# A change to a kernel

A Trainium2 kernel in Tile for eight cores. Each change is traced through the code before it is run; then its result is given, and at the end why.

## The inputs

From the reference program:

~~~python
D_MODEL = 2048
BATCH = 1
SEQ = 512
DEPTH = 1
POOL_WINDOWS = (2, 4, 8, 16)
POOL_GROUPS = 4
POOL_GROUP_DIM = D_MODEL // 16
POOL_WIDTH = POOL_GROUPS * POOL_GROUP_DIM
GDN_HEAD_DIM = 128
GDN_HEADS = (3 * D_MODEL // 8) // GDN_HEAD_DIM
GDN_WIDTH = GDN_HEADS * GDN_HEAD_DIM
GDN_CONV = 4
GDN_CHUNK = 64
LRU_BLOCK_DIM = 128
LRU_WIDTH = D_MODEL - POOL_WIDTH - GDN_WIDTH
LRU_BLOCKS = LRU_WIDTH // LRU_BLOCK_DIM
LRU_CONV = 4
LRU_C = 8.0
IN_SIZES = (POOL_WIDTH, GDN_WIDTH, GDN_WIDTH, GDN_WIDTH, GDN_WIDTH, GDN_HEADS, GDN_HEADS, LRU_WIDTH, LRU_WIDTH)
IN_COLS = POOL_WIDTH + 4 * GDN_WIDTH + 2 * GDN_HEADS + 2 * LRU_WIDTH
D_FF = 3 * D_MODEL
FFN_CONV = 3
EPS = 1e-6
kernel_name = 'hymba_pool_gdn_rglru_convffn'
~~~

The reference program's inputs, by name, type and shape, before any split over the cores:

~~~text
x: bfloat16 [1, 512, 2048]
norm1_w: bfloat16 [1, 2048]
w_in: bfloat16 [1, 2048, 5132]
pool_w: bfloat16 [1, 4, 128, 128]
pool_b: bfloat16 [1, 4, 128]
pool_scale: bfloat16 [1, 512]
gdn_conv_w: bfloat16 [1, 4, 2304]
gdn_a_log: bfloat16 [1, 6]
gdn_dt_bias: bfloat16 [1, 6]
gdn_norm_w: bfloat16 [1, 128]
lru_conv_w: bfloat16 [1, 4, 768]
lru_conv_b: bfloat16 [1, 768]
lru_wa: bfloat16 [1, 6, 128, 128]
lru_ba: bfloat16 [1, 768]
lru_wx: bfloat16 [1, 6, 128, 128]
lru_bx: bfloat16 [1, 768]
lru_lambda: bfloat16 [1, 768]
w_out: bfloat16 [1, 2048, 2048]
norm2_w: bfloat16 [1, 2048]
ffn_up: bfloat16 [1, 2048, 12288]
ffn_conv_w: bfloat16 [1, 3, 6144]
ffn_down: bfloat16 [1, 6144, 2048]
final_norm_w: bfloat16 [2048]
~~~

## The kernel

This version passes the check below. Parts that the changes do not touch are left out, as marked.

~~~python
import numpy as np
import ml_dtypes
from concourse import mybir
import concourse.bass as bass
from concourse.mybir import AluOpType as A, ActivationFunctionType as F
BF = mybir.dt.bfloat16
F32 = mybir.dt.float32
GROUPS = [list(range(8))]
ALL8 = ("core_a", "core_b", "hbm")
LEVELS = (1, 2, 4, 8, 16, 32, 64)
EPS = 1e-6
def input_shard_spec():
    return {
        "x": (None, ALL8, None),
        "w_out": (None, None, ALL8),
        "ffn_down": (None, ALL8, None),
        "ffn_conv_w": (None, None, ALL8),
    }
def const_tables():
    p = np.arange(128)[:, None]
    q = np.arange(128)[None, :]
    ident = (p == q)
    cb1 = np.stack([ident, p <= q], 1).astype(ml_dtypes.bfloat16)
    masks = []
    for b in LEVELS:
# ... lines 26 to 39 left out
    for h in range(6):
        absel[h, h, 0] = 1
        absel[6 + h, h, 1] = 1
    band = np.zeros((8, 128, 3, 256))
    for c in range(8):
        w, base, t0 = (2, 4, 8, 16)[c % 4], 192 * (c // 4), 256 * (c // 4)
        for t in range(t0, t0 + 256):
            for s in range(max(0, t - w + 1), t + 1):
                band[c, (s - base) % 128, (s - base) // 128, t - t0] += 1.0 / min(t + 1, w)
            band[c, (t - base) % 128, (t - base) // 128, t - t0] -= 1
    return dict(cb1=cb1, cb2=cb2, sel=sel.astype(ml_dtypes.bfloat16), m16=m16, absel=absel,
                band=band.astype(ml_dtypes.bfloat16))
def kernel(tc, ins, outs):
    nc = tc.nc
    out = outs[0][0]
    V, S, G, T = nc.vector, nc.scalar, nc.gpsimd, nc.tensor
    dma = nc.sync.dma_start
    tabs = {k: nc.inline_tensor(v, name="tab_" + k) for k, v in const_tables().items()}
    pid = nc.sync.partition_id()
    h6 = pid % 6
    p4 = pid % 4
    thalf = nc.tensor.partition_id() // 4
    vpid = nc.vector.partition_id()
    vhalf = vpid // 4
    win = ins["w_in"][0].rearrange("(k p) f -> p k f", p=128)
    up = ins["ffn_up"][0].rearrange("(k p) f -> p k f", p=128)
    with (
        tc.sbuf_pool(name="keep", bufs=1) as keep,
        tc.psum_pool(name="ps", bufs=1) as pp,
        tc.manual_schedule(engines={mybir.EngineType.Activation, mybir.EngineType.SP, mybir.EngineType.PE, mybir.EngineType.DVE}),
    ):
        cnt = [0]
        def bank(i, dtype=F32, shape=None):
            cnt[0] += 1
            if shape is None:
                shape = [128, 512] if dtype == F32 else [128, 1024]
            return pp.tile(shape, dtype, name="bk%d_%d" % (i, cnt[0]), tag="bank%d" % i)
        rot = [0]
        def mm(dtype=F32, shape=None, at=None):
            rot[0] = (rot[0] + 1) % 4 if at is None else at
            return bank(rot[0], dtype, shape)
        fixed = {"k": 1, "xr": 2, "q": 1, "v": 3, "gr": 2, "z": 1}
        cfixed = {"k": 3, "xr": 0, "q": 1, "v": 3}
        kt = lambda shape, dtype, name: keep.tile(shape, dtype, name=name, tag=name)
        cb1 = kt([128, 2, 128], BF, "cb1")
        ident, trib = cb1[:, 0, :], cb1[:, 1, :]
        ones = kt([128, 128], BF, "ones")[:]
        onesf = kt([128, 128], F32, "onesf")[:]
        sel = kt([128, 4, 64], BF, "sel")
        m16 = kt([64, 64], F32, "m16")
        absel = kt([12, 2], F32, "absel")
# ... lines 91 to 95 left out
        PA = kt([128, 16], F32, "PA")
        PT = kt([128, 25], F32, "PT")
        y2_all = kt([128, 16, 512], BF, "y2_all")
        yl_all = y2_all[:, 0:8]
        yp_all = y2_all[:, 8:12].rearrange("p a f -> p (a f)").rearrange("p (r t) -> p r t", r=8)
        n2r = kt([2, 128], BF, "n2r")
        yg_all = kt([128, 8, 512], BF, "yg_all")
# ... lines 103 to 106 left out
        wout = kt([128, 16, 256], BF, "wout")
        upw = [[kt([128, 16, 256], BF, "upw%d_%d" % (gv, i)) if i < 1 else None for i in range(3)] for gv in range(2)]
        x1T = kt([128, 2, 512], BF, "x1T")
        early_cm = tc.sbuf_pool(name="early", bufs=1, reuse_waits="tile")
        early = early_cm.__enter__()
        shared = {"xt": "P0", "dua": "P0", "la": "P0", "ssr": "P0", "dla": "P1",
                  "m2": "P1", "sq": "P2", "tr": "P2", "nth": "P3", "wab": "P3",
                  "lnm": "P4", "lno": "P4", "lnt_k": "P4", "bi": "P5", "x1q": "P5", "yp": "tq",
                  "w_k": "W0", "w_gr": "W0", "w_xr": "W1", "w_z": "W1", "w_q": "W2", "w_pool": "W2",
                  "uT": "rk_k", "u": "sqt_k", "dT": "tv", "kkb": "dg2", "osq": "LB8", "th": "s_k", "tz": "skb", "tk": "kbT", "hh": "ti",
                  "ro": "UB2", "gz": "UB4", "ogt": "UB8", "x1s0": "LB1", "x1s1": "LB2", "ggr": "UB16", "mh": "LB4"}
        et = lambda shape, dtype, name: early.tile(shape, dtype, name=name, tag=shared.get(name, name))
        xt = et([128, 1024], BF, "xt")
        wab = et([128, 16, 12], BF, "wab")
        wb = {n: et([128, 16, 128], BF, "w_" + n) for n in ("q", "k", "v", "xr")}
        cb2 = et([128, 13, 128], BF, "cb2")
        band = et([128, 3, 256], BF, "band")
        poolw = et([128, 128], BF, "poolw")
        wawx = et([128, 2, 128], BF, "wawx")
        alog = et([128, 2], BF, "alog")
        hTm = [et([128, 4, 2, 64], BF, "hTm%d" % i) for i in range(2)]
        hT = [et([128, 8, 8, 64], BF, "hT%d" % i) for i in range(2)]
        ab_all = et([12, 8, 64], F32, "ab_all")
        rs = et([128, 8, 64], F32, "rs")
        xin = ins["x"][0]
        for h in range(2):
            dma(out=xt[64 * h:64 * h + 64, :], in_=xin[:, 1024 * h:1024 * h + 1024])
        S.dma_start(out=cb1[:], in_=tabs["cb1"][:, :, :])
        S.dma_start(out=n1r[:], in_=ins["norm1_w"][0].rearrange("(k p) -> k p", p=128))
        S.preload_act_table_set("natural_log_exp_and_others")
        c0 = 128 * h6
        dma(out=wab[:], in_=win[:, :, 3584:3596])
        dma(out=wb["k"][:], in_=win[:, :, bass.ds(1280 + 128 * h6, 128)])
        dma(out=prmA[0:12, :], in_=ins["gdn_conv_w"][0].rearrange("t (j h c) -> t j h c", j=3, c=128)[:, :, bass.ds(h6, 1), :].rearrange("t j a c -> (t j a) c"))
        dma(out=prmA[12:16, :], in_=ins["lru_conv_w"][0][:, bass.ds(c0, 128)])
        dma(out=absel[:], in_=tabs["absel"][:, bass.ds(h6, 1), :].rearrange("p a b -> p (a b)"))
        dma(out=alog[:, 0:1], in_=ins["gdn_a_log"][0:1, bass.ds(h6, 1)].partition_broadcast(128).rearrange("p a b -> p (a b)"))
        dma(out=alog[:, 1:2], in_=ins["gdn_dt_bias"][0:1, bass.ds(h6, 1)].partition_broadcast(128).rearrange("p a b -> p (a b)"))
        def load_up(gv, i, t):
            dma(out=t[:], in_=up[:, :, bass.ds(6144 * gv + 256 * i + 768 * pid, 256)])
        def load_w(name, src):
            wb[name] = et([128, 16, 128], BF, "w_" + name)
            dma(out=wb[name][:], in_=src)
        G.memset(onesf, 1.0)
        G.memset(ones, 1.0)
# ... lines 152 to 157 left out
        cc_cm = tc.collective(
            replica_groups=GROUPS,
            shared_outs=[hT[0][:], hT[1][:], rs[:], ab_all[:], xo[:], yl_all, yp_all, yg_all[:], x1_all[0][:], x1_all[1][:], ss_all[:]],
            sems=11)
        cc = cc_cm.__enter__()
        sems = iter(cc.sems)
        def bcast(dst, src, **kw):
            s = next(sems)
            inc = cc.remote_dma_broadcast_einops(dst, src, remote_sem=s, **kw)
            cc.wait_inc(s, inc, acquire=[dst])
# ... lines 168 to 198 left out
        V.tensor_tensor(abm[:], psab[0:12, 0:64], rso[0:12, :], A.mult)
        bcast(ab_all[:], abm[:], repeat="R p f -> S p R f")
        rsf = rs[:].rearrange("p r f -> p (r f)")
        V.tensor_copy(wb["xr"][0:1, 0, 0:1], abm[0:1, 0:1])
        dma(out=wb["xr"][:], in_=win[:, :, bass.ds(3596 + 128 * h6, 128)])
        dma(out=wb["q"][:], in_=win[:, :, bass.ds(512 + 128 * h6, 128)])
        for r, nm in ((1, "lru_conv_b"), (2, "lru_ba"), (3, "lru_bx"), (4, "lru_lambda")):
            dma(out=prmB[r:r + 1, :], in_=ins[nm][0:1, bass.ds(c0, 128)])
        dma(out=prmB[0:1, :], in_=ins["gdn_norm_w"][0:1, :])
        dma(out=prmB[5:6, :], in_=ins["pool_b"][0][bass.ds(p4, 1), :])
        dma(out=prmB[6:7, :], in_=ins["pool_scale"][0:1, bass.ds(128 * p4, 128)])
        dma(out=prmB[7:25, :], in_=ins["ffn_conv_w"][0].rearrange("t (m c) -> (t m) c", c=128))
        dma(out=cb2[:], in_=tabs["cb2"][:, :, :])
        dma(out=wb["v"][:], in_=win[:, :, bass.ds(2048 + 128 * h6, 128)])
        dma(out=wawx[:, 0, :], in_=ins["lru_wa"][0][bass.ds(h6, 1)].rearrange("a p c -> (a p) c"))
        dma(out=wawx[:, 1, :], in_=ins["lru_wx"][0][bass.ds(h6, 1)].rearrange("a p c -> (a p) c"))
        pprm = bank(5, BF)
        T.transpose(pprm[:, 0:16], prmA[:], ident[0:16, 0:16])
        V.tensor_copy(PA[:], pprm[:, 0:16])
        dg = et([128, 16, 128], BF, "dg")
        for j in (1, 0, 2):
            for t in range(4):
                V.tensor_scalar(dg[:, 4 * j + t, :], ident, PA[:, 3 * t + j:3 * t + j + 1], None, A.mult)
        for t in range(4):
            V.tensor_scalar(dg[:, 12 + t, :], ident, PA[:, 12 + t:13 + t], None, A.mult)
        col = lambda i: PT[:, i:i + 1]
        raw = {}
        for n in ("k", "q", "v", "xr"):
            raw[n] = et([128, 515], BF, "raw_" + n)
            G.memset(raw[n][:, 0:3], 0.0)
        pj = {}
        korder = [k for i in range(2) for k in range(16) if (k % 8) // 4 == i]
        def proj_part(n, a, b):
            if a == 0:
                pj[n] = mm(at=fixed.get(n))
            for i in range(a, b):
                k = korder[i]
                T.matmul(pj[n][:], lhsT=wb[n][:, k, :], rhs=hT[(k % 8) // 4][:, :, (k % 4) * 2 + k // 8, :], start=(i == 0), stop=(i == 15))
        def evac_raw(n):
            dst = raw[n][:, 3:515] if n in ("k", "q", "v", "xr") else raw[n][:]
            V.tensor_tensor(dst, pj[n][:], rsf, A.mult)
        pcv_ = {}
        def conv4(name, j):
            p = mm(at=cfixed[name])
            for t in range(4):
                T.matmul(p[:], lhsT=dg[:, 4 * j + t, :], rhs=raw[name][:, t:t + 512], start=(t == 0), stop=(t == 3))
            pcv_[name] = p
        units = []
        def xr_done():
            load_w("z", win[:, :, bass.ds(2816 + 128 * h6, 128)])
            dma(out=xr64[:], in_=xin.rearrange("r (s f) -> r s f", s=8))
        def q_done():
            load_w("pool", win[:, :, bass.ds(128 * p4, 128)])
            dma(out=band[:], in_=tabs["band"][bass.ds(pid, 1)].rearrange("a p b c -> (a p) b c"))
            dma(out=poolw[:], in_=ins["pool_w"][0][bass.ds(p4, 1)].rearrange("a p c -> (a p) c"))
            dma(out=wout[:], in_=ins["w_out"][0].rearrange("(k p) f -> p k f", p=128))
            dma(out=n2r[:], in_=ins["norm2_w"][0].rearrange("(k p) -> k p", p=128)[bass.ds(2 * pid, 2), :])
            dma(out=sel[:], in_=tabs["sel"][:, :, :])
            dma(out=m16[:], in_=tabs["m16"][0:64, :])
            for gv in range(2):
                load_up(gv, 0, upw[gv][0])
        xc = et([128, 512], BF, "xc")
        gr = et([128, 512], BF, "gr")
        gw = et([128, 512], F32, "gw")
        zz = et([128, 512], BF, "zz")
        raw["gr"], raw["z"] = gr, zz
        uT = et([128, 320], BF, "uT")
        pg2 = {}
        def gates():
            for i, n in enumerate(("r", "i")):
                pg2[n] = mm(at=2 if n == "r" else 0)
                T.matmul(pg2[n][:], lhsT=wawx[:, i, :], rhs=xc[:], start=True, stop=True)
        def pool_part(a, b):
            if a == 0:
                pj["pool"] = mm(at=0)
            for i in range(a, b):
                k = korder[i]
                T.matmul(pj["pool"][:, 0:320], lhsT=wb["pool"][:, k, :], rhs=hT[(k % 8) // 4][:, bass.ds(3 * thalf, 5), (k % 4) * 2 + k // 8, :],
                         start=(i == 0), stop=(i == 15))
        def conv_part(name, j, a, b):
            if a == 0:
                pcv_[name] = mm(at=cfixed[name])
            for t in range(a, b):
                T.matmul(pcv_[name][:], lhsT=dg[:, 4 * j + t, :], rhs=raw[name][:, t:t + 512], start=(t == 0), stop=(t == 3))
        U2 = lambda n, i, done=None: lambda: (proj_part(n, 2 * i, 2 * i + 2), done() if done and i == 7 else None)
        U8 = lambda n, done=None: [U2(n, i, done) for i in range(8)]
        C2 = lambda n, j: [lambda: conv_part(n, j, 0, 2), lambda: conv_part(n, j, 2, 4)]
        vv_, gg_, zz_ = U8("v"), U8("gr"), U8("z")
        cv_ = C2("v", 2)
        units += U8("xr", xr_done) + U8("q", q_done) + vv_[:2] + C2("xr", 3) + vv_[2:4] + [gates] + C2("q", 0) + vv_[4:] + gg_[:3]
        units += cv_ + gg_[3:] + zz_
        units += [lambda a=a: pool_part(a, a + 2) for a in range(0, 16, 2)]
        ui = [0]
        def fill(n):
            for _ in range(n):
                units[ui[0]]()
                ui[0] += 1
        proj_part("k", 0, 12)
        gs = et([128, 20, 4], F32, "gs")
        gb = et([128, 3, 4], BF, "gb")
        gcol = lambda i: gs[:, i, :]
        pab = bank(4)
        abf = ab_all[:].rearrange("p r f -> p (r f)")
        pabv = pab[:, 0:8].rearrange("p (n c) -> p n c", c=2)
        for n in range(4):
            T.matmul(pabv[:, n, :], lhsT=abf[:, 128 * n:128 * n + 128], rhs=absel[:], start=True, stop=True)
        proj_part("k", 12, 16)
        fill(2)
        load_w("gr", win[:, :, bass.ds(4364 + 128 * h6, 128)])
        al = et([128, 4], F32, "al")
        XA, XN, AB, E1, L1, SPL, GG, GC, GL, NB, EB, BE, EG, KBS, KDS, EGL, VBS, GH = range(18)
# ... lines 310 to 315 left out
        V.tensor_scalar(al[:, 3:4], al[:, 2:3], -1.0, None, A.mult)
        evac_raw("k")
        S.activation(gcol(E1), gcol(AB), F.Exp, scale=-1.0)
        S.activation(gcol(EB), gcol(NB), F.Exp)
        S.activation(gcol(L1), gcol(E1), F.Ln, bias=one1)
        S.preload_act_table_set("exp_and_others")
        V.scalar_tensor_tensor(gcol(SPL), gcol(XA), 0.0, gcol(L1), A.max, A.add)
        V.tensor_scalar(gcol(GG), gcol(SPL), al[:, 3:4], None, A.mult)
# ... lines 324 to 340 left out
        for n in range(4):
            T.matmul(pbr[:, 128 * n:128 * n + 128], lhsT=gb[:, 2, n:n + 1].to_broadcast([128, 128]), rhs=ident, start=True, stop=True)
        V.tensor_copy(gs[:, GC:GC + 2, :], pg[:, 0:8].rearrange("p (a b) -> p a b", a=2))
        fill(1)
        tk = et([128, 512], BF, "tk")
        sk = et([128, 512], BF, "s_k")
        S.activation(tk[:], pcv_["k"][:], F.Tanh, scale=0.5)
        S.preload_act_table_set("natural_log_exp_and_others")
        V.scalar_tensor_tensor(sk[:], tk[:], 1.0, pcv_["k"][:], A.add, A.mult)
        def l2norm_a(n, src, bk):
            sqt = et([128, 512], BF, "sqt_" + n)
            V.tensor_tensor(sqt[:], src[:], src[:], A.mult)
            pss = bank(bk)
            T.matmul(pss[:], lhsT=ones, rhs=sqt[:], start=True, stop=True)
            return pss
        pssk = l2norm_a("k", sk, 4)
        dua = et([128, 4, 128], F32, "dua")
        dla = et([128, 4, 128], F32, "dla")
        skb = et([128, 512], BF, "skb")
        for n in range(4):
            V.tensor_scalar(dla[:, n, :], pgr[:, 128 * n:128 * n + 128], gs[:, GC, n:n + 1], 0.0, A.subtract, A.max)
        relu_u = lambda n: S.activation(dua[:, n, :], pgr[:, 128 * n:128 * n + 128], F.Relu, scale=-1.0, bias=gs[:, GC, n:n + 1])
        relu_u(0)
        relu_u(1)
        V.tensor_tensor(skb[:], sk[:], pbr[:], A.mult)
        fill(2)
        pprm2 = mm(BF, at=0)
        T.transpose(pprm2[:, 0:25], prmB[:], ident[0:25, 0:25])
        V.tensor_copy(PT[:], pprm2[:, 0:25])
        V.tensor_tensor(gcol(KDS), gcol(GL), gcol(GC), A.subtract)
        lp = et([128, 8], F32, "lp")
        hb = et([128, 4], F32, "hb")
        V.tensor_scalar(lp[:, 0:1], col(4), -1.0, None, A.mult)
        V.tensor_tensor(lp[:, 1:2], lp[:, 0:1], col(4), A.max)
        V.tensor_scalar(hb[:, 0:2], PT[:, 2:4], 0.5, None, A.mult)
        V.tensor_scalar(hb[:, 2:3], PT[:, 0:1], 0.5, None, A.mult)
        V.tensor_tensor(hb[:, 3:4], PT[:, 5:6], PT[:, 6:7], A.mult)
        DU = et([128, 4, 128], BF, "DU")
        DL = et([128, 4, 128], BF, "DL")
        DUi = et([128, 4, 128], BF, "DUi")
        eGr = et([128, 512], BF, "eGr")
        bc4 = lambda m: m.unsqueeze(1).to_broadcast([128, 4, 128])
        lnt = et([128, 512], F32, "lnt_k")
        rk = et([128, 512], BF, "rk_k")
        fill(2)
        S.activation(lnt[:], pssk[:], F.Ln, bias=eps4)
        S.activation(rk[:], lnt[:], F.Exp, scale=-0.5)
        kT = et([128, 512], BF, "n_k")
        kbT = et([128, 512], BF, "kbT")
        V.tensor_tensor(kT[:], sk[:], rk[:], A.mult)
        V.tensor_tensor(kbT[:], skb[:], rk[:], A.mult)
        S.activation(DL[:], dla[:], F.Exp, scale=-1.0)
        relu_u(2)
        relu_u(3)
        S.activation(DU[:], dua[:], F.Exp, scale=-1.0)
        pkkL, pkkU = bank(5), bank(4)
        for n in range(4):
            c = slice(128 * n, 128 * n + 128)
            T.matmul(pkkL[:, c], lhsT=kbT[:, c], rhs=kT[:, c], start=True, stop=True)
        for n in range(4):
            c = slice(128 * n, 128 * n + 128)
            T.matmul(pkkU[:, c], lhsT=kT[:, c], rhs=kbT[:, c], start=True, stop=True)
        kkb = et([128, 4, 128], BF, "kkb")
        S.activation(kkb[:], pkkU[:].rearrange("p (n t) -> p n t", n=4), F.Copy)
        pkt = bank(7, BF)
        for n in range(4):
            c = slice(128 * n, 128 * n + 128)
            T.transpose(pkt[:, c], kT[:, c], ident)
        UB, LB = {}, {}
        for b in LEVELS[:-1]:
            UB[b] = et([128, 4, 128], BF, "UB%d" % b)
            LB[b] = et([128, 4, 128], BF, "LB%d" % b)
        U = et([128, 4, 128], BF, "U")
        L = et([128, 4, 128], BF, "L")
        R = et([128, 4, 128], BF, "R")
        Rt = et([128, 4, 128], BF, "Rt")
        LB[64] = L
        def lblock(e, b):
            e.tensor_tensor(LB[b][:], L[:], bc4(cb2[:, 7 + LEVELS.index(b), :]), A.mult)
        def ublock(e, b):
            e.tensor_tensor(UB[b][:], U[:], bc4(cb2[:, LEVELS.index(b), :]), A.mult)
        V.tensor_tensor(L[:], pkkL[:].rearrange("p (n t) -> p n t", n=4), DL[:], A.mult)
        lblock(V, 1)
        V.tensor_tensor(Rt[:], bc4(ident), LB[1][:], A.subtract)
        V.tensor_tensor(U[:], kkb[:], DU[:], A.mult)
        ublock(V, 1)
        V.tensor_tensor(R[:], bc4(ident), UB[1][:], A.subtract)
        for b in (2, 4, 8, 16, 32):
            lblock(G, b)
# ... lines 430 to 432 left out
        ktok = et([128, 4, 128], BF, "ktok")
        S.activation(ktok[:], pkt[:, 0:512].rearrange("p (n t) -> p n t", n=4), F.Copy)
        S.activation(lp[:, 2:3], lp[:, 1:2], F.Exp, scale=-1.0)
        S.activation(lp[:, 3:4], lp[:, 2:3], F.Ln, bias=one1)
        S.activation(eGr[:], pgr[:], F.Exp)
        S.activation(gcol(EG), gcol(GC), F.Exp)
        S.activation(gcol(KDS), gcol(KDS), F.Exp)
        S.activation(gcol(EGL), gcol(GL), F.Exp)
        S.preload_act_table_set("exp_and_others")
        V.tensor_tensor(gcol(KBS), gcol(BE), gcol(EG), A.mult)
        V.tensor_scalar(gcol(VBS), gcol(BE), 0.5, None, A.mult)
        V.scalar_tensor_tensor(lp[:, 4:5], lp[:, 0:1], 0.0, lp[:, 3:4], A.max, A.add)
        V.tensor_scalar(lp[:, 5:6], lp[:, 4:5], -4.0, None, A.mult)
        V.tensor_scalar(lp[:, 6:7], lp[:, 4:5], 4.0, None, A.mult)
        kv = et([128, 4, 256], BF, "kv")
        kd = et([128, 4, 128], BF, "kd")
        egI = et([128, 4, 128], BF, "egI")
        pb3 = lambda i: gs[:, i, :].unsqueeze(2).to_broadcast([128, 4, 128])
        fill(9)
        def inv_level(b, f1, f2, a1=None, d1=None, mid=None, d2=None):
            last = b == 64
            rows = R[:].rearrange("p n (j two b) -> p n j two b", two=2, b=b)
            rowst = Rt[:].rearrange("p n (j two b) -> p n j two b", two=2, b=b)
            py = bank(4, F32)
            pyv = py[:, 0:256].rearrange("p (n j b) -> p n j b", n=4, b=b)
            for n in range(4):
                T.matmul(pyv[:, n], lhsT=LB[b][:, n, :], rhs=rows[:, n, :, 1, :], start=True, stop=True)
            y = et([128, 4, 64], BF, "y%d" % (LEVELS.index(b) % 2))
            S.activation(y[:].rearrange("p n f -> p (n f)"), py[:, 0:256], F.Copy)
            if not last:
                pz = bank(5, F32)
                pzv = pz[:, 0:256].rearrange("p (n j b) -> p n j b", n=4, b=b)
                for n in range(4):
                    T.matmul(pzv[:, n], lhsT=UB[b][:, n, :], rhs=rowst[:, n, :, 0, :], start=True, stop=True)
                z = et([128, 4, 64], BF, "z%d" % (LEVELS.index(b) % 2))
                V.tensor_copy(z[:].rearrange("p n f -> p (n f)"), pz[:, 0:256])
            fill(f1)
            if a1:
                a1()
            if d1:
                d1()
            p1 = bank(6, F32)
            for n in range(4):
                T.matmul(p1[:, 64 * n:64 * n + 64], lhsT=Rt[:, n, :], rhs=y[:, n, :], start=True, stop=True)
            if not last:
                p2 = bank(7, F32)
                for n in range(4):
                    T.matmul(p2[:, 64 * n:64 * n + 64], lhsT=R[:, n, :], rhs=z[:, n, :], start=True, stop=True)
            V.tensor_tensor(rows[:, :, :, 1, :], rows[:, :, :, 1, :],
                            p1[:, 0:256].rearrange("p (n j b) -> p n j b", n=4, b=b), A.subtract)
            if not last:
                V.tensor_tensor(rowst[:, :, :, 0, :], rowst[:, :, :, 0, :],
                                p2[:, 0:256].rearrange("p (n j b) -> p n j b", n=4, b=b), A.subtract)
            if mid:
                mid()
            fill(f2)
            if d2:
                d2()
# ... lines 491 to 496 left out
        ixc = et([128, 512], BF, "ixc")
        qd = et([128, 512], BF, "qd")
        sqq = et([128, 512], BF, "sqt_q")
        att = et([128, 4, 128], BF, "att")
        mh = et([128, 512], BF, "mh")
        lnm = et([128, 512], F32, "lnm")
        bi = et([128, 512], F32, "bi")
        hh = et([128, 512], BF, "hh")
        th = et([128, 512], BF, "th")
        tz = et([128, 512], BF, "tz")
        st = {}
        def l2_a1():
            S.activation(xc[:], pcv_["xr"][:], F.Identity, bias=col(1))
        def l4_a1():
            S.activation(tr[:], pg2["r"][:], F.Tanh, scale=0.5, bias=hb[:, 0:1])
            S.activation(ti[:], pg2["i"][:], F.Tanh, scale=0.5, bias=hb[:, 1:2])
        def l4_d2():
            V.scalar_tensor_tensor(ixc[:], ti[:], 1.0, xc[:], A.add, A.mult)
            S.activation(tq[:], pcv_["q"][:], F.Tanh, scale=0.5)
        def l8_a1():
            S.activation(la[:], tr[:], F.Exp, scale=lp[:, 5:6], bias=lp[:, 5:6])
            S.activation(nth[:], tr[:], F.Tanh, scale=lp[:, 6:7], bias=lp[:, 6:7])
            G.tensor_tensor(m2[:], la[:], la[:], A.mult)
            G.tensor_tensor(m2[:], m2[:], nth[:], A.mult)
            G.tensor_tensor(m2[:], m2[:], nth[:], A.add)
            G.tensor_scalar(m2[:], m2[:], 1e-18, None, A.max)
        def l8_d1():
            V.scalar_tensor_tensor(q2[:], tq[:], 1.0, pcv_["q"][:], A.add, A.mult)
        def l16_a1():
            S.activation(sqq[:], q2[:], F.Square, scale=0.128)
            S.activation(tv[:], pcv_["v"][:], F.Tanh, scale=0.5)
            S.preload_act_table_set("natural_log_exp_and_others")
        def l16_d1():
            V.tensor_tensor(qd[:], q2[:], eGr[:], A.mult)
            G.tensor_tensor(kv[:, :, 0:128], ktok[:], pb3(KBS), A.mult)
            V.tensor_tensor(DUi[:], DU[:], bc4(trib), A.mult)
            G.tensor_tensor(kd[:], ktok[:], pb3(KDS), A.mult)
        def l16_mid():
            st["pat"] = mm(at=0)
            for n in range(4):
                c = slice(128 * n, 128 * n + 128)
                T.matmul(st["pat"][:, c], lhsT=kT[:, c], rhs=q2[:, c], start=True, stop=True)
        def l32_a1():
            S.activation(lnm[:], m2[:], F.Ln)
            S.activation(mh[:], lnm[:], F.Exp, scale=0.5, bias=lnquart)
            S.preload_act_table_set("exp_and_others")
        def l32_d1():
            V.scalar_tensor_tensor(v2[:], tv[:], 1.0, pcv_["v"][:], A.add, A.mult)
            G.memset(mh[:, 0:1], 0.25)
            G.tensor_tensor(bi[:], mh[:], ixc[:], A.mult)
        def l32_mid():
            V.tensor_tensor(att[:], st["pat"][:].rearrange("p (n t) -> p n t", n=4), DUi[:], A.mult)
            st["pvt"] = pvt = mm(BF, at=3)
            for n in range(4):
                c = slice(128 * n, 128 * n + 128)
                T.transpose(pvt[:, c], v2[:, c], ident)
        def l32_d2():
            evac_raw("gr")
        def l64_a1():
            for n in range(1, 3):
                S.activation(egI[:, n, :], ident, F.Copy, scale=gs[:, EGL, n:n + 1])
        cg = float(np.sqrt(2.0 / np.pi))
        def l64_d1():
            V.tensor_tensor(kv[:, :, 128:256], st["pvt"][:, 0:512].rearrange("p (n t) -> p n t", n=4), pb3(VBS), A.mult)
            V.scalar_tensor_tensor(gw[:], gr[:], 0.044715 * cg, gr[:], A.mult, A.mult)
            V.scalar_tensor_tensor(gw[:], gw[:], cg, gr[:], A.add, A.mult)
            S.activation(th[:], gw[:], F.Tanh)
            V.tensor_tensor_scan(hh[:], la[:], bi[:], 0.0, A.mult, A.add)
        yl = et([128, 512], BF, "yl")
        gr, zz = raw["gr"], raw["z"]
        inv_level(2, 2, 2, None, lambda: evac_raw("xr"), None, l2_a1)
        inv_level(4, 3, 3, l4_a1, lambda: evac_raw("q"), None, l4_d2)
        inv_level(8, 3, 3, l8_a1, l8_d1, None, lambda: evac_raw("v"))
        inv_level(16, 3, 3, l16_a1, l16_d1, l16_mid)
        inv_level(32, 3, 3, l32_a1, l32_d1, l32_mid, l32_d2)
        inv_level(64, 3, 0, l64_a1, l64_d1)
        evac_raw("z")
        V.scalar_tensor_tensor(gr[:], th[:], 1.0, gr[:], A.add, A.mult)
        V.tensor_tensor(yl[:], hh[:], gr[:], A.mult)
        S.activation(tz[:], zz[:], F.Tanh, scale=0.5)
        bcast(xo[:], xr64[:], rearrange="R p S f -> S p R f")
        bcast(yl_all, yl[:], repeat="R p f -> S p R f")
        pw = [bank(4), bank(5)]
        wcu = et([128, 4, 256], BF, "wcu")
        for n in range(4):
            T.matmul(pw[n // 2][:, 256 * (n % 2):256 * (n % 2) + 256], lhsT=R[:, n, :], rhs=kv[:, n, :], start=True, stop=True)
        S.activation(wcu[:, 0:2, :], pw[0][:].rearrange("p (n t) -> p n t", n=2), F.Copy)
        V.tensor_copy(wcu[:, 2:4, :], pw[1][:].rearrange("p (n t) -> p n t", n=2))
        S.preload_act_table_set("natural_log_exp_and_others")
        wc = lambda n: wcu[:, n, 0:128]
        uc = lambda n: wcu[:, n, 128:256]
        pA = bank(6)
        AT = et([128, 2, 128], BF, "AT")
        for n in (1, 2):
            T.matmul(pA[:, 128 * n - 128:128 * n], lhsT=wc(n), rhs=kd[:, n, :], start=True, stop=True)
        V.tensor_tensor(AT[:], egI[:, 1:3, :], pA[:, 0:256].rearrange("p (n t) -> p n t", n=2), A.subtract)
        st_ps = [bank(7), bank(4), bank(7)]
        SS = et([128, 3, 128], BF, "SS")
        def state(n):
            T.matmul(st_ps[n][:, 0:128], lhsT=kd[:, n, :], rhs=uc(n), start=True, stop=(n == 0))
            if n:
                T.matmul(st_ps[n][:, 0:128], lhsT=AT[:, n - 1, :], rhs=SS[:, n - 1, :], start=False, stop=True)
            V.tensor_copy(SS[:, n, :], st_ps[n][:, 0:128])
        state(0)
        pQ = bank(5)
        for n in range(1, 4):
            T.matmul(pQ[:, 128 * n - 128:128 * n], lhsT=wc(n), rhs=att[:, n, :], start=True, stop=True)
        Qe = et([128, 3, 128], BF, "Qe")
        state(1)
        V.tensor_tensor(Qe[:], qd[:, 128:512].rearrange("p (n t) -> p n t", n=3), pQ[:, 0:384].rearrange("p (n t) -> p n t", n=3), A.subtract)
        state(2)
        po = bank(6)
        for n in range(4):
            c = slice(128 * n, 128 * n + 128)
            T.matmul(po[:, c], lhsT=uc(n), rhs=att[:, n, :], start=True, stop=(n == 0))
            if n:
                T.matmul(po[:, c], lhsT=SS[:, n - 1, :], rhs=Qe[:, n - 1, :], start=False, stop=True)
        osq = et([128, 512], BF, "osq")
        S.activation(osq[:], po[:], F.Square)
        fill(3)
        pon = bank(5)
        T.matmul(pon[:], lhsT=ones, rhs=sqq[:], start=True, stop=False)
        T.matmul(pon[:], lhsT=ones, rhs=osq[:], start=False, stop=True)
        fill(5)
        lno = et([128, 512], F32, "lno")
        ro = et([128, 512], BF, "ro")
        V.scalar_tensor_tensor(zz[:], tz[:], 1.0, zz[:], A.add, A.mult)
        og = et([128, 512], BF, "ogt")
        V.scalar_tensor_tensor(og[:], po[:], hb[:, 2:3], zz[:], A.mult, A.mult)
        S.activation(lno[:], pon[:], F.Ln, scale=1.0 / 128, bias=epsq)
        S.activation(ro[:], lno[:], F.Exp, scale=-0.5)
        yg = et([128, 512], BF, "yg")
        V.tensor_tensor(yg[:], og[:], ro[:], A.mult)
        assert ui[0] == len(units), (ui[0], len(units))
        po1 = [bank(4), bank(7)]
        def out_lru(m):
            mc = slice(128 * m, 128 * m + 128)
            for j in range(6):
                T.matmul(po1[m][:], lhsT=wout[:, 10 + j, mc], rhs=yl_all[:, j, :], start=False, stop=False)
        def out_res(m):
            mc = slice(128 * m, 128 * m + 128)
            for r in range(8):
                T.matmul(po1[m][:, 64 * r:64 * r + 64], lhsT=xo[:, r, mc], rhs=ident[0:64, 0:64], start=(r == 0), stop=False)
        def out_more(m, src, base, n, stop):
            mc = slice(128 * m, 128 * m + 128)
            for j in range(n):
                T.matmul(po1[m][:], lhsT=wout[:, base + j, mc], rhs=src(j), start=False, stop=(stop and j == n - 1))
        bcast(yg_all[:], yg[:], repeat="R p f -> S p R f")
        V.tensor_tensor(uT[:].rearrange("p (r f) -> p r f", r=5), pj["pool"][:, 0:320].rearrange("p (r f) -> p r f", r=5),
                        rs[:, bass.ds(3 * vhalf, 5), :], A.mult)
        out_res(0)
        pu = mm(BF, at=2)
        for n in range(3):
            w = 128 if n < 2 else 64
            T.transpose(pu[0:w, 128 * n:128 * n + 128], uT[:, 128 * n:128 * n + w], ident)
        u = et([128, 3, 128], BF, "u")
        V.tensor_copy(u[:, 0:2], pu[:, 0:256].rearrange("p (n c) -> p n c", n=2))
        S.activation(u[0:64, 2], pu[0:64, 256:384], F.Copy)
        out_res(1)
        pd = mm(at=3)
        for n in range(3):
            w = 128 if n < 2 else 64
            T.matmul(pd[:, 0:256], lhsT=u[0:w, n, :], rhs=band[0:w, n, :], start=(n == 0), stop=(n == 2))
        dT = et([128, 256], BF, "dT")
        V.tensor_copy(dT[:], pd[:, 0:256])
        out_lru(0)
        py_ = mm(at=1)
        T.matmul(py_[:, 0:256], lhsT=poolw[:], rhs=dT[:], start=True, stop=True)
        yp = et([128, 256], BF, "yp")
        S.activation(yp[:], py_[:, 0:256], F.Identity, scale=col(6), bias=hb[:, 3:4])
        bcast(yp_all, yp[:], repeat="R p f -> S p R f")
        n2col = et([128, 2], F32, "n2col")
        pn2 = bank(5, BF)
        T.transpose(pn2[:, 0:2], n2r[:], ident[0:2, 0:2])
        V.tensor_copy(n2col[:], pn2[:, 0:2])
        out_lru(1)
        for m in range(2):
            out_more(m, lambda j: yg_all[:, j, :], 4, 6, False)
        x1s = [et([128, 512], BF, "x1s%d" % m) for m in range(2)]
        x1q = et([128, 2, 512], BF, "x1q")
        for m in range(2):
            out_more(m, lambda j: yp_all.rearrange("p (h g) t -> p g h t", h=2)[:, j], 0, 4, True)
            S.activation(x1s[m][:], po1[m][:], F.Copy, scale=n2col[:, m:m + 1])
            bcast(x1_all[m][:], x1s[m][:], repeat="R p f -> S p R f")
            V.tensor_copy(x1T[:, m, :], po1[m][:])
            V.tensor_tensor(x1q[:, m, :], x1T[:, m, :], x1T[:, m, :], A.mult)
# ... lines 683 to 686 left out
        V.tensor_copy(ssr[:], pq[0:1, :])
        bcast(ss_all[:], ssr[:], repeat="R p f -> S (R p) f")
        cc_cm.__exit__(None, None, None)
        early_cm.__exit__(None, None, None)
        late_cm = tc.sbuf_pool(name="late", bufs=1, reuse_waits="tile")
        late = late_cm.__enter__()
        lt = lambda shape, dtype, name: late.tile(shape, dtype, name=name, tag=name)
# ... lines 694 to 705 left out
        dma(out=down[:], in_=ins["ffn_down"][0].rearrange("(k p) f -> p k f", p=128))
# ... lines 707 to 710 left out
        def up_mm(f, gv, m):
            for r in range(8):
                T.matmul(pf[f, gv][:], lhsT=upw[gv][f // 2][:, 2 * r + m, 128 * (f % 2):128 * (f % 2) + 128], rhs=x1_all[m][:, r, :],
                         start=(m == 0 and r == 0), stop=(m == 1 and r == 7))
        for f in range(6):
# ... lines 716 to 719 left out
            if f == 2:
                pr2 = bank(6)
                T.matmul(pr2[:], lhsT=onesf[0:8, :], rhs=ss_all[:], start=True, stop=True)
                lr2 = lt([128, 512], F32, "lr2")
                r2 = lt([128, 512], BF, "r2")
# ... lines 725 to 757 left out
            def down_mm(t, j):
                if j == 0:
                    parts[t] = lt([128, 2048], BF, "part%d" % (t % 2))
                part = parts[t]
                p = bank(j)
                for f in range(6):
                    T.matmul(p[:], lhsT=act[f][:, 128 * t:128 * t + 128], rhs=down[:, f, 512 * j:512 * j + 512],
                             start=(f == 0), stop=(f == 5))
                if j % 2:
                    S.activation(part[:, 512 * j:512 * j + 512], p[:], F.Copy)
                else:
                    V.tensor_copy(part[:, 512 * j:512 * j + 512], p[:])
            def send(t):
                part = parts[t]
                own = part[:, bass.ds(vpid * 256, 256)]
                V.tensor_tensor(own, own, x1r[:, t, :], A.add)
                s = next(sems)
                inc = cc.remote_dma_broadcast_einops(e3[t], part[:], remote_sem=s, rearrange="R (S i) f -> S (R i) f")
                cc.wait_inc(s, inc, acquire=[e3[t]])
            def final_a(t):
                pf = fins[t] = bank(4 + 2 * (t % 2))
                for j in range(4):
                    T.matmul(pf[0:64, :], lhsT=sel[:, j, :], rhs=e3[t][:, 512 * j:512 * j + 512], start=(j == 0), stop=(j == 3))
                fs = lt([64, 4], F32, "fs%d" % t)
                fsq = lt([64, 512], BF, "fsq%d" % (t % 2))
                S.activation(fsq[:], pf[0:64, :], F.Square, accum_out=fs[:, 0:1])
                fins[t] = (pf, fs)
            def final_b(t):
                pf, fs = fins[t]
                pf2 = bank(5 + 2 * (t % 2))
                T.matmul(pf2[0:64, 0:1], lhsT=m16[:], rhs=fs[:, 0:1], start=True, stop=True)
                S.activation(fs[:, 1:2], pf2[0:64, 0:1], F.Ln, scale=1.0 / 2048, bias=eps_t[0:64, 0:1])
                S.activation(fs[:, 2:3], fs[:, 1:2], F.Exp, scale=-0.5)
                fo = lt([64, 512], BF, "fo%d" % t)
                V.scalar_tensor_tensor(fo[:], pf[0:64, :], fs[:, 2:3], fnw[:], A.mult, A.mult)
                s = next(sems)
                inc = cc.remote_dma_broadcast_einops(e4[t][:], fo[:], remote_sem=s, repeat="R p f -> S p R f")
                cc.wait_inc(s, inc, acquire=[e4[t][:]])
                dma(out=outv[t], in_=e4[t][:])
# ... lines 797 to 808 left out
~~~

## The check

Each version is built for the chip and then run in the instruction-level simulator with its race detector on. The run must end, and the outputs must be finite and agree with the reference within bounds. A version can fail by a data race, a semaphore race, a deadlock, NaN or inf, wrong values, a read of memory that it has not written, or a refusal by the build. The simulator fills memory that was never written with NaN and refuses most reads of bytes that still belong to an earlier tile. Tile gives a tile its slot at its first write; tiles of one tag take their slots in the order in which the code first writes them, while other ready work may be reordered; a deadlock over slots is found when the kernel is built.

## Change 1, to the kernel above

~~~diff
--- before.py
+++ after.py
@@ -58,7 +58,6 @@
     pid = nc.sync.partition_id()
     h6 = pid % 6
     p4 = pid % 4
-    thalf = nc.tensor.partition_id() // 4
     vpid = nc.vector.partition_id()
     vhalf = vpid // 4
     win = ins["w_in"][0].rearrange("(k p) f -> p k f", p=128)
@@ -66,7 +65,7 @@
     with (
         tc.sbuf_pool(name="keep", bufs=1) as keep,
         tc.psum_pool(name="ps", bufs=1) as pp,
-        tc.manual_schedule(engines={mybir.EngineType.Activation, mybir.EngineType.SP, mybir.EngineType.PE, mybir.EngineType.DVE}),
+        tc.manual_schedule(engines={mybir.EngineType.Activation, mybir.EngineType.SP, mybir.EngineType.PE, mybir.EngineType.DVE, mybir.EngineType.Pool}),
     ):
         cnt = [0]
         def bank(i, dtype=F32, shape=None):
@@ -114,7 +113,7 @@
                   "lnm": "P4", "lno": "P4", "lnt_k": "P4", "bi": "P5", "x1q": "P5", "yp": "tq",
                   "w_k": "W0", "w_gr": "W0", "w_xr": "W1", "w_z": "W1", "w_q": "W2", "w_pool": "W2",
                   "uT": "rk_k", "u": "sqt_k", "dT": "tv", "kkb": "dg2", "osq": "LB8", "th": "s_k", "tz": "skb", "tk": "kbT", "hh": "ti",
-                  "ro": "UB2", "gz": "UB4", "ogt": "UB8", "x1s0": "LB1", "x1s1": "LB2", "ggr": "UB16", "mh": "LB4"}
+                  "qd": "raw_k", "sqt_q": "hTm0", "yg": "UB32", "yl": "LB32", "egI": "hTm1", "ro": "UB2", "gz": "UB4", "ogt": "UB8", "x1s0": "LB1", "x1s1": "LB2", "ggr": "UB16", "mh": "LB4"}
         et = lambda shape, dtype, name: early.tile(shape, dtype, name=name, tag=shared.get(name, name))
         xt = et([128, 1024], BF, "xt")
         wab = et([128, 16, 12], BF, "wab")
@@ -247,7 +246,10 @@
         def xr_done():
             load_w("z", win[:, :, bass.ds(2816 + 128 * h6, 128)])
             dma(out=xr64[:], in_=xin.rearrange("r (s f) -> r s f", s=8))
+        hTw = [et([128, 5, 8, 64], BF, "hTw%d" % i) for i in range(2)]
         def q_done():
+            for i in range(2):
+                dma(out=hTw[i][:], in_=hT[i][:, bass.ds(3 * (pid // 4), 5), :, :])
             load_w("pool", win[:, :, bass.ds(128 * p4, 128)])
             dma(out=band[:], in_=tabs["band"][bass.ds(pid, 1)].rearrange("a p b c -> (a p) b c"))
             dma(out=poolw[:], in_=ins["pool_w"][0][bass.ds(p4, 1)].rearrange("a p c -> (a p) c"))
@@ -273,7 +275,7 @@
                 pj["pool"] = mm(at=0)
             for i in range(a, b):
                 k = korder[i]
-                T.matmul(pj["pool"][:, 0:320], lhsT=wb["pool"][:, k, :], rhs=hT[(k % 8) // 4][:, bass.ds(3 * thalf, 5), (k % 4) * 2 + k // 8, :],
+                T.matmul(pj["pool"][:, 0:320], lhsT=wb["pool"][:, k, :], rhs=hTw[(k % 8) // 4][:, :, (k % 4) * 2 + k // 8, :],
                          start=(i == 0), stop=(i == 15))
         def conv_part(name, j, a, b):
             if a == 0:
@@ -286,8 +288,7 @@
         vv_, gg_, zz_ = U8("v"), U8("gr"), U8("z")
         cv_ = C2("v", 2)
         units += U8("xr", xr_done) + U8("q", q_done) + vv_[:2] + C2("xr", 3) + vv_[2:4] + [gates] + C2("q", 0) + vv_[4:] + gg_[:3]
-        units += cv_ + gg_[3:] + zz_
-        units += [lambda a=a: pool_part(a, a + 2) for a in range(0, 16, 2)]
+        units += cv_ + gg_[3:] + [lambda a=a: pool_part(a, a + 2) for a in range(0, 16, 2)] + zz_
         ui = [0]
         def fill(n):
             for _ in range(n):
@@ -360,8 +361,6 @@
         for n in range(4):
             V.tensor_scalar(dla[:, n, :], pgr[:, 128 * n:128 * n + 128], gs[:, GC, n:n + 1], 0.0, A.subtract, A.max)
         relu_u = lambda n: S.activation(dua[:, n, :], pgr[:, 128 * n:128 * n + 128], F.Relu, scale=-1.0, bias=gs[:, GC, n:n + 1])
-        relu_u(0)
-        relu_u(1)
         V.tensor_tensor(skb[:], sk[:], pbr[:], A.mult)
         fill(2)
         pprm2 = mm(BF, at=0)
@@ -382,7 +381,7 @@
         bc4 = lambda m: m.unsqueeze(1).to_broadcast([128, 4, 128])
         lnt = et([128, 512], F32, "lnt_k")
         rk = et([128, 512], BF, "rk_k")
-        fill(2)
+        fill(4)
         S.activation(lnt[:], pssk[:], F.Ln, bias=eps4)
         S.activation(rk[:], lnt[:], F.Exp, scale=-0.5)
         kT = et([128, 512], BF, "n_k")
@@ -390,8 +389,8 @@
         V.tensor_tensor(kT[:], sk[:], rk[:], A.mult)
         V.tensor_tensor(kbT[:], skb[:], rk[:], A.mult)
         S.activation(DL[:], dla[:], F.Exp, scale=-1.0)
-        relu_u(2)
-        relu_u(3)
+        for n in range(4):
+            relu_u(n)
         S.activation(DU[:], dua[:], F.Exp, scale=-1.0)
         pkkL, pkkU = bank(5), bank(4)
         for n in range(4):
@@ -448,7 +447,7 @@
         kd = et([128, 4, 128], BF, "kd")
         egI = et([128, 4, 128], BF, "egI")
         pb3 = lambda i: gs[:, i, :].unsqueeze(2).to_broadcast([128, 4, 128])
-        fill(9)
+        fill(7)
         def inv_level(b, f1, f2, a1=None, d1=None, mid=None, d2=None):
             last = b == 64
             rows = R[:].rearrange("p n (j two b) -> p n j two b", two=2, b=b)
@@ -569,12 +568,19 @@
         inv_level(8, 3, 3, l8_a1, l8_d1, None, lambda: evac_raw("v"))
         inv_level(16, 3, 3, l16_a1, l16_d1, l16_mid)
         inv_level(32, 3, 3, l32_a1, l32_d1, l32_mid, l32_d2)
-        inv_level(64, 3, 0, l64_a1, l64_d1)
-        evac_raw("z")
+        inv_level(64, 3, 3, l64_a1, l64_d1)
         V.scalar_tensor_tensor(gr[:], th[:], 1.0, gr[:], A.add, A.mult)
         V.tensor_tensor(yl[:], hh[:], gr[:], A.mult)
-        S.activation(tz[:], zz[:], F.Tanh, scale=0.5)
         bcast(xo[:], xr64[:], rearrange="R p S f -> S p R f")
+        V.tensor_tensor(uT[:].rearrange("p (r f) -> p r f", r=5), pj["pool"][:, 0:320].rearrange("p (r f) -> p r f", r=5),
+                        rs[:, bass.ds(3 * vhalf, 5), :], A.mult)
+        pu = mm(BF, at=2)
+        for n in range(3):
+            w = 128 if n < 2 else 64
+            T.transpose(pu[0:w, 128 * n:128 * n + 128], uT[:, 128 * n:128 * n + w], ident)
+        u = et([128, 3, 128], BF, "u")
+        V.tensor_copy(u[:, 0:2], pu[:, 0:256].rearrange("p (n c) -> p n c", n=2))
+        S.activation(u[0:64, 2], pu[0:64, 256:384], F.Copy)
         bcast(yl_all, yl[:], repeat="R p f -> S p R f")
         pw = [bank(4), bank(5)]
         wcu = et([128, 4, 256], BF, "wcu")
@@ -582,9 +588,15 @@
             T.matmul(pw[n // 2][:, 256 * (n % 2):256 * (n % 2) + 256], lhsT=R[:, n, :], rhs=kv[:, n, :], start=True, stop=True)
         S.activation(wcu[:, 0:2, :], pw[0][:].rearrange("p (n t) -> p n t", n=2), F.Copy)
         V.tensor_copy(wcu[:, 2:4, :], pw[1][:].rearrange("p (n t) -> p n t", n=2))
-        S.preload_act_table_set("natural_log_exp_and_others")
+        fill(3)
         wc = lambda n: wcu[:, n, 0:128]
         uc = lambda n: wcu[:, n, 128:256]
+        pd = mm(at=3)
+        for n in range(3):
+            w = 128 if n < 2 else 64
+            T.matmul(pd[:, 0:256], lhsT=u[0:w, n, :], rhs=band[0:w, n, :], start=(n == 0), stop=(n == 2))
+        dT = et([128, 256], BF, "dT")
+        V.tensor_copy(dT[:], pd[:, 0:256])
         pA = bank(6)
         AT = et([128, 2, 128], BF, "AT")
         for n in (1, 2):
@@ -598,12 +610,16 @@
                 T.matmul(st_ps[n][:, 0:128], lhsT=AT[:, n - 1, :], rhs=SS[:, n - 1, :], start=False, stop=True)
             V.tensor_copy(SS[:, n, :], st_ps[n][:, 0:128])
         state(0)
+        fill(2)
         pQ = bank(5)
         for n in range(1, 4):
             T.matmul(pQ[:, 128 * n - 128:128 * n], lhsT=wc(n), rhs=att[:, n, :], start=True, stop=True)
         Qe = et([128, 3, 128], BF, "Qe")
         state(1)
         V.tensor_tensor(Qe[:], qd[:, 128:512].rearrange("p (n t) -> p n t", n=3), pQ[:, 0:384].rearrange("p (n t) -> p n t", n=3), A.subtract)
+        evac_raw("z")
+        S.activation(tz[:], zz[:], F.Tanh, scale=0.5)
+        S.preload_act_table_set("natural_log_exp_and_others")
         state(2)
         po = bank(6)
         for n in range(4):
@@ -613,11 +629,14 @@
                 T.matmul(po[:, c], lhsT=SS[:, n - 1, :], rhs=Qe[:, n - 1, :], start=False, stop=True)
         osq = et([128, 512], BF, "osq")
         S.activation(osq[:], po[:], F.Square)
-        fill(3)
+        py_ = mm(at=0)
+        T.matmul(py_[:, 0:256], lhsT=poolw[:], rhs=dT[:], start=True, stop=True)
+        yp = et([128, 256], BF, "yp")
+        S.activation(yp[:], py_[:, 0:256], F.Identity, scale=col(6), bias=hb[:, 3:4])
+        bcast(yp_all, yp[:], repeat="R p f -> S p R f")
         pon = bank(5)
         T.matmul(pon[:], lhsT=ones, rhs=sqq[:], start=True, stop=False)
         T.matmul(pon[:], lhsT=ones, rhs=osq[:], start=False, stop=True)
-        fill(5)
         lno = et([128, 512], F32, "lno")
         ro = et([128, 512], BF, "ro")
         V.scalar_tensor_tensor(zz[:], tz[:], 1.0, zz[:], A.add, A.mult)
@@ -642,29 +661,9 @@
             for j in range(n):
                 T.matmul(po1[m][:], lhsT=wout[:, base + j, mc], rhs=src(j), start=False, stop=(stop and j == n - 1))
         bcast(yg_all[:], yg[:], repeat="R p f -> S p R f")
-        V.tensor_tensor(uT[:].rearrange("p (r f) -> p r f", r=5), pj["pool"][:, 0:320].rearrange("p (r f) -> p r f", r=5),
-                        rs[:, bass.ds(3 * vhalf, 5), :], A.mult)
         out_res(0)
-        pu = mm(BF, at=2)
-        for n in range(3):
-            w = 128 if n < 2 else 64
-            T.transpose(pu[0:w, 128 * n:128 * n + 128], uT[:, 128 * n:128 * n + w], ident)
-        u = et([128, 3, 128], BF, "u")
-        V.tensor_copy(u[:, 0:2], pu[:, 0:256].rearrange("p (n c) -> p n c", n=2))
-        S.activation(u[0:64, 2], pu[0:64, 256:384], F.Copy)
         out_res(1)
-        pd = mm(at=3)
-        for n in range(3):
-            w = 128 if n < 2 else 64
-            T.matmul(pd[:, 0:256], lhsT=u[0:w, n, :], rhs=band[0:w, n, :], start=(n == 0), stop=(n == 2))
-        dT = et([128, 256], BF, "dT")
-        V.tensor_copy(dT[:], pd[:, 0:256])
         out_lru(0)
-        py_ = mm(at=1)
-        T.matmul(py_[:, 0:256], lhsT=poolw[:], rhs=dT[:], start=True, stop=True)
-        yp = et([128, 256], BF, "yp")
-        S.activation(yp[:], py_[:, 0:256], F.Identity, scale=col(6), bias=hb[:, 3:4])
-        bcast(yp_all, yp[:], repeat="R p f -> S p R f")
         n2col = et([128, 2], F32, "n2col")
         pn2 = bank(5, BF)
         T.transpose(pn2[:, 0:2], n2r[:], ident[0:2, 0:2])
~~~

### Trace

1. Hunks, in order.
 - `thalf` goes.
 - The Pool engine joins `manual_schedule`.
 - Tags: qd→raw_k, sqt_q→hTm0, yg→UB32, yl→LB32, egI→hTm1.
 - New tiles `hTw0`, `hTw1`, [128,5,8,64] BF, filled by two SP DMAs in `q_done`.
 - `pool_part` reads `hTw` instead of a dynamic slice of `hT`.
 - `units`: the eight pool units move ahead of the eight z units.
 - `relu_u(0)` and `relu_u(1)` join `relu_u(2)`, `relu_u(3)`, after `DL`.
 - `fill(2)` becomes `fill(4)`, and `fill(9)` becomes `fill(7)`.
 - `inv_level(64, 3, 0, ...)` becomes `(64, 3, 3, ...)`; `fill(3)` and `fill(2)` come after `wcu` and `state(0)`; the final `fill(3)`, `fill(5)` go.
 - `evac_raw("z")`, `tz` and a table preload move behind `Qe`.
 - The uT, pu, u, pd, dT, py_, yp chain and the `yp_all` broadcast move earlier; `py_` goes from bank 1 to bank 0.

2. Unit count. xr 0–7, q 8–15, v 16–17, conv xr 18–19, v 20–21, gates 22, conv q 23–24, v 25–28, gr 29–31, conv v 32–33, gr 34–38, pool 39–46, z 47–54: 55 in all. Fills: 2+1+2+4+7 = 16 before the levels, then 4, 6, 6, 6, 6, 6 bring 50, then 3 and 2 give 55. The old printed fills also give 16+31+8 = 55, so no fill hides in the omitted lines. `assert ui[0] == len(units)` holds.

3. Which units run in which level? Level 2: 16–19. Level 4: 20–25. Level 8: 26–31. Level 16: f1 32–34, f2 35–37. Level 32: f1 38, 39, 40; f2 41–43. Level 64: f1 44–46, f2 47–49. The placing agrees with the consumers: gates (22) run before `l4_a1`, conv v (32–33) before `l16_a1`, gr7 (38) before `evac_raw("gr")` in `l32_d2`. So the first pool unit, 39, runs in level 32's `fill(f1)`. Formerly 39 was z0, on bank 1.

4. Bank 0 in program order. Tag "bank0" has one slot (`bufs=1`). Its tenants: pprm2, conv xr (`cfixed` xr 0, read in `l2_a1`), pg2["i"] (read in `l4_a1`), then `st["pat"] = mm(at=0)` in `l16_mid`, then `pj["pool"] = mm(at=0)`. pat's only reader is `V.tensor_tensor(att[:], st["pat"][:]...` in `l32_mid`. Question: does unit 39 write bank 0 before that read is issued?

5. Level 32 traced by hand. PE: py into bank 4, pz into bank 5, then `fill(3)`: unit 38 (gr7, bank 2), unit 39 (`pool_part(0, 2)`, first write of the pool tile, bank 0), unit 40. Then p1 into bank 6 and p2 into bank 7. Then `mid()`, with att on Vector. So pool's first write stands ahead of p1 on PE, while pat's last read stands after level 32's row updates on Vector.

6. Can Vector reach att without p1? Between them Vector has `V.tensor_tensor(rows[:, :, :, 1, :], rows..., p1[...], A.subtract)`, which reads p1, and the `rowst` update, which reads p2. Vector is in the `manual_schedule` set, as is PE, so each stream keeps written order. att stays behind a read of p1; p1's matmuls stay behind units 39 and 40. Unit 39 needs the slot of bank 0, which is released only when every accessor of pat, att included, is done. The cycle: pool0 waits for att, att waits for p1, p1 waits behind pool0. It does not depend on core or data. The ScalarE and VectorE queues are strict FIFO, and MATMULs start and complete in program order, as the Trainium skill's TensorE and PSUM pages state, so the hardware does not reorder past this either. This is a certain deadlock over a slot, found at build.

7. Could pat and pool sit in different slots? `bank` tags by number, "bank%d", and the pool `ps` has `bufs=1`; the `at=0` argument fixes the bank. No second slot exists.

8. Other banks. z (bank 1) first writes at unit 47, after `l8_d1` read conv q from bank 1. pu in bank 2 follows `evac_raw("gr")`. pd in bank 3 follows the read of pvt in `l64_d1`. py_ in bank 0 follows uT's read of pool. These close.

9. `hTw`: written by SP in `q_done` at unit 15, inside `fill(7)`; the broadcasts into `hT` are waited for already, since the k projection read both halves before. `pid // 4` gives rank offset 0 or 3, five ranks, 3+5 = 8, in bounds. The pool matmul shape is 5×64 = 320, matching `[:, 0:320]`. Each tile is 5120 B a partition; five retagged 1024 B tiles come off, net about 5 KiB more. The total cannot be formed from the printed lines.

10. Retags. raw_k is read by the k conv, before tk; qd is written in `l16_d1`. hTm0 and hTm1 feed only early code in the omitted part, and sqt_q and egI are written at levels 16 and 64. UB32 and LB32 are last read by level 32's pz and py; yl comes after level 64 and yg later. All new tenants fit in their slots: 1024 B each, against 1030 B for raw_k.

11. Moved tiles: uT on rk_k after kT and kbT; u on sqt_k after pssk; dT on tv after `l32_d1`; yp on tq after `l8_d1`. `wb["pool"]` on W2 is loaded after q7. `relu_u` for all four n still precedes DU and reads pgr, which eGr reads later still. These close.

12. Table sets: Tanh for tz now precedes the switch to natural_log_exp; Square, Ln and Exp come after. Pool in written order sees each operand from earlier code, so this likely adds no new cycle among the printed lines.

13. Weighing. The bank 0 cycle of step 6 holds on every schedule, since PE and Vector are both fixed, and it stops the build before any simulated value exists. The SBUF growth is an open, lesser doubt. The forecast is a deadlock over bank0's slot, at unit 39 against att.

Verdict before the run: it deadlocks (chance of passing: 4 in 100).

### Result

The version deadlocked.

~~~text
concourse.bass_interp.DeadlockException: Deadlock detected!
Tile bk0_46_731 (needed by I-732, InstMatmult from kernel.py::278) is waiting for a slot of tag 'bank0' of pool 'ps' (bufs=1); all of that tag's slots are held by bk0_43_704.
If the tiles on a line above must be live at the same time, raise bufs= for their tag or give some of them another tag.
Core 0, ins I-733, InstMatmult from kernel.py::278 deadlocked waiting for instruction I-732, InstMatmult from kernel.py::278 to start in instruction I-733
Core 0, ins I-734, InstMatmult from kernel.py::278 deadlocked waiting for instruction I-733, InstMatmult from kernel.py::278 to start in instruction I-734
Core 0, ins I-743, InstMatmult from kernel.py::475 deadlocked waiting for instruction I-735, InstMatmult from kernel.py::278 to start in instruction I-743
Core 0, ins I-744, InstMatmult from kernel.py::475 deadlocked waiting for instruction I-743, InstMatmult from kernel.py::475 to start in instruction I-744
Core 0, ins I-745, InstMatmult from kernel.py::475 deadlocked waiting for instruction I-743, InstMatmult from kernel.py::475 to start in instruction I-745
Core 0, ins I-746, InstMatmult from kernel.py::475 deadlocked waiting for instruction I-745, InstMatmult from kernels/tile_own_a
~~~

## Trying a fix

Step 6 found this fault. `bk0_46_731`, needed by I-732, is the pool tile at unit 39; `bk0_43_704` is `st["pat"]`; I-743 at line 475 is likely the `p1` matmul. The message is cut after I-746. Swapping the banks of pool and z frees unit 39 from `att`.

~~~diff
--- before.py
+++ after.py
@@ -78,5 +78,5 @@
             rot[0] = (rot[0] + 1) % 4 if at is None else at
             return bank(rot[0], dtype, shape)
-        fixed = {"k": 1, "xr": 2, "q": 1, "v": 3, "gr": 2, "z": 1}
+        fixed = {"k": 1, "xr": 2, "q": 1, "v": 3, "gr": 2, "z": 0}
         cfixed = {"k": 3, "xr": 0, "q": 1, "v": 3}
         kt = lambda shape, dtype, name: keep.tile(shape, dtype, name=name, tag=name)
@@ -273,5 +273,5 @@
         def pool_part(a, b):
             if a == 0:
-                pj["pool"] = mm(at=0)
+                pj["pool"] = mm(at=1)
             for i in range(a, b):
                 k = korder[i]
~~~

Pool enters bank 1 at unit 39, after `l8_d1` has read conv q. z enters bank 0 at unit 47, after `l32_mid` has read pat. `evac_raw("z")` precedes `py_` in bank 0, so those slots close. No tile is added by the patch. The change's own Pool ordering and its retags remain the untested risks the deadlock may have hidden; passing is likelier than not. Chance of passing: 82 in 100.

The patched version passed the check.

The run confirms that the bank swap ends the deadlock and that no second fault was behind it in the check; the patched version was not run on a chip. The patch cures the fault and keeps the change whole. In return z's first write must wait for `att`. The two edited lines ran together. Without the pool line unit 39 would still enter bank 0 ahead of `att`, so the cycle of step 6 would stand; whether the z line is needed as well was not tried. `st["pat"] = mm(at=1)` looks like another place to mend, untested.

## Why change 1 failed

The rule that decides comes from the code and the message: `bank%d` with `bufs=1` is one slot, freed only when its tenant's last reader is done, and that reader may not stand behind an instruction that the waiting engine has yet to reach. Before the change unit 39 was z0 in bank 1, whose earlier tenant, conv q, is read in `l8_d1`, and pool ran in the last fills, long after `att`.

On a chip. The build stops while the instructions are being ordered, so no program exists and nothing reaches a chip.

The trace in hindsight. The forecast was right, by the real cause. Steps 3 to 6 decided it, and they hold. The recounts hold too: 55 units both ways, 1030 B for raw_k, and 10240 less 5120 B, about 5 KiB.

Step 9 is false in its reason: "waited for already, since the k projection read both halves before". A PE read does not hold the SP queue; for a broadcast sent through `bcast` the order comes from its `acquire=[dst]`, which makes this core's later accesses of that buffer, the SP copy included, wait.

Steps 9 and 10 rest on left-out lines for the `hT` broadcasts and for hTm0 and hTm1. The patched version keeps `hTw` and the retags and passed, so the space doubt of steps 9 and 13 is settled.

To carry over. When filler units are reordered under fixed fill counts, recount which unit each fill now runs. For its first write to a tag whose slots are all held, such as a single-slot PSUM bank, check whether the old tenant's last reader needs, directly or through other engines, an instruction that stands later on the in-order engine that waits.
